# A change to a kernel

A Trainium2 kernel in raw Bass. Each change is traced through the code before it is run; then its result is given, and at the end why.

## The inputs

From the reference program:

~~~python
D_MODEL = 1024
BATCH = 1
SEQ = 512
DEPTH = 4
N_MIXERS = 3
EPS = 1e-6
N_GLA = (DEPTH + 2) // 3
N_SGU = (DEPTH + 1) // 3
N_FOX = DEPTH // 3
GLA_HEADS = 4
GLA_DK = D_MODEL // (2 * GLA_HEADS)
GLA_DV = D_MODEL // GLA_HEADS
GLA_KD = GLA_HEADS * GLA_DK
GLA_VD = GLA_HEADS * GLA_DV
GLA_RANK = 16
GLA_NORMALIZER = 16.0
GLA_CHUNK = 64
GLA_IN = 2 * GLA_KD + 2 * GLA_VD + GLA_RANK
SGU_WIDTH = D_MODEL
SGU_GROUPS = 4
SGU_GDIM = SGU_WIDTH // SGU_GROUPS
SGU_CHUNK = 128
SGU_IN = 3 * SGU_WIDTH
FOX_HEADS = 16
FOX_DH = 64
FOX_AD = FOX_HEADS * FOX_DH
FOX_BLOCK = 128
FOX_IN = 4 * FOX_AD + FOX_HEADS
FORGET_BIAS_INIT = 2.0
DEPTH_2 = 2
N_MIXERS_2 = 2
NEG_INF = -1e30
MIX_WIDTH = D_MODEL
TOK_WIDTH = 3 * MIX_WIDTH // 4
MEM_WIDTH = MIX_WIDTH // 4
DILATED_GROUPS = ((128, 1), (512, 4), (2048, 16))
ATT_HEAD_DIM = 64
ATT_HEADS = TOK_WIDTH // ATT_HEAD_DIM
HEADS_PER_GROUP = ATT_HEADS // len(DILATED_GROUPS)
BAND_BLOCK = 64
REL_BUCKETS = 32
REL_MAX_DIST = 1024
def setup_inputs(seed=0):
    out = dict(first_inputs(seed))
    for name, value in second_inputs(seed + 1).items():
        if name != "x":
            out[name + "_2"] = value
    return out
def setup_inputs(seed=0):
    import zlib
    import numpy as np
    out = dict(_drawn_inputs(seed))
    spreads = {}
    factors = {'fox_b_f': 75.176, 'dn_out_norm_2': 19.72, 'fox_g_q': 3.718, 'fox_g_k': 3.915}
    for name, (base, spread) in spreads.items():
        noise = np.random.default_rng([zlib.crc32(name.encode()), seed]).standard_normal(out[name].shape)
        drawn = base * np.exp(spread * noise) if base else spread * noise
        out[name] = jnp.asarray(drawn.astype(out[name].dtype))
    for name, factor in factors.items():
        out[name] = (out[name] * factor).astype(out[name].dtype)
    return out
~~~

## The kernel

This version passes the check below. Parts that the changes do not touch are left out, as marked.

~~~python
import itertools
from contextlib import ExitStack
import concourse.bass as bass
from concourse import mybir
F32 = mybir.dt.float32
F32R = mybir.dt.float32r
I8 = mybir.dt.int8
BF16 = mybir.dt.bfloat16
ALU = mybir.AluOpType
ACT = mybir.ActivationFunctionType
AX = mybir.AxisListType.X
P = 128
S = 512
TT = S // P
D = 1024
KT = D // P
# ... lines 17 to 22 left out
GH, GDK, GDV = 4, 128, 256
# ... lines 24 to 26 left out
FH, FD = 16, 64
AH, AHG = 12, 4
DILS = (1, 4, 16)
HALF = 64
NBUCKET, MAXDIST = 32, 1024
MH, MD, ML = 4, 64, 256
NH = 6
# ... lines 34 to 36 left out
class Group(dict):
    def __getattr__(self, name):
        return self[name]
    def __setattr__(self, name, value):
        self[name] = value
def program(nc, io, out):
    ctx = ExitStack()
    with ctx:
# ... lines 45 to 50 left out
        PS = ctx.enter_context(nc.psum_tensor("PS", [P, 8, 512], F32))
        x = sb("x", [P, TT, D])
        with nc.sbuf_tensor("hT_a", [P, KT, S], F32) as hT_a, nc.sbuf_tensor("hT_b", [P, KT, S], F32) as hT_b:
            pass
        hT_hi = sb("hT_hi", [P, KT, S], F32R)
        hT_lo = sb("hT_lo", [P, KT, S], F32R)
        with nc.sbuf_tensor("w_raw", [P, NS, CK, BW], F32) as w_raw:
# ... lines 58 to 67 left out
        eps = sb("eps", [P, 1])
        identr = sb("identr", [32, 32], F32R)
# ... lines 70 to 80 left out
        ps_evac = sem("ps_evac")
# ... lines 82 to 87 left out
        def then_dve(ins):
            own["dve"] += 1
            ins.then_inc(dve_own, 1)
            nc.vector.wait_ge(dve_own, own["dve"])
# ... lines 92 to 157 left out
        def dve_feed(upto):
            for n in range(fed.dve, min(upto + 1, len(chunks))):
                m = width(n)
                nc.vector.wait_ge(w_hidone, n + 1)
                nc.vector.tensor_tensor(w_lo[:, n % NS, :, 0:m], w_raw[:, n % NS, :, 0:m],
                                        w_hi[:, n % NS, :, 0:m].bitcast(F32), ALU.subtract).then_inc(w_lodone, 1)
# ... lines 164 to 170 left out
        def form_pass(form, n, c, k, a_hi, a_lo, start, stop):
            if form[0] == "T":
                _, bank, at = form
# ... lines 174 to 176 left out
            _, bank, order, t, at, m = form
# ... lines 178 to 210 left out
        def small_dve(n, m):
# ... lines 212 to 215 left out
            nc.vector.tensor_tensor(small_lo[:, :, 0:m], small_raw[:, :, 0:m],
                                    small_hi[:, :, 0:m].bitcast(F32), ALU.subtract).then_inc(small.split, 1)
# ... lines 218 to 239 left out
        def vcol(name, at=0, n=KT):
# ... lines 241 to 262 left out
        def act_loads():
            at = 0
            for src, n in vec_src:
                nc.scalar.dma_start(vrows[at:at + n, :], src).then_inc(vec_landed, 16)
# ... lines 267 to 308 left out
        def dve_setup():
            nc.vector.memset(eps[:], EPS).then_inc(vcols_done, 1)
# ... lines 311 to 319 left out
        def act_bands():
            nc.scalar.wait_ge(vecT_done, 2)
            nc.scalar.activation(band.rows[:], PS[0:AHG, 4:7, :], ACT.Copy).then_inc(band_rows, 1)
            nc.scalar.wait_ge(band_rows, 1)
            nc.scalar.dma_start(scr_rows.rearrange("(g h) n -> h g n", h=AHG), band.rows[:]).then_inc(band_flat, 16)
# ... lines 325 to 347 left out
        start = region("start", xn=([P, TT, D],), mod=([P, 4, 4 * BW],), pad=([P, 2, BW],), tabs=([NBUCKET + 1, 3, 512],),
                       rows=([AHG, 3, 512],), table=([NBUCKET + 1, AH],))
# ... lines 350 to 450 left out
        def pre_act_rows(q, xw, src, nt):
            for t in range(nt):
# ... lines 453 to 455 left out
                nc.scalar.activation(q.st[:, 8 + t:9 + t], q.st[:, t:t + 1], ACT.Sqrt, bias=eps[:]).then_inc(q.pre.sd, 1)
        def pre_act_cols(q, scale, nt, place):
            for k in range(KT):
# ... lines 459 to 462 left out
                nc.scalar.activation(hf[:, k % 2, 0:nt * P], place(k), ACT.Identity, scale=scale[:, k:k + 1],
                                     bias=0.0).then_inc(q.pre.hf, 1)
# ... lines 465 to 469 left out
        def pre_dve_cols(q, a_hi, a_lo, nt):
            for k in range(KT):
                nc.vector.wait_ge(q.pre.hf, q.kb + k + 1)
                then_dve(nc.vector.tensor_copy(a_hi[:, k, :], hf[:, k % 2, 0:nt * P]))
                nc.vector.tensor_tensor(a_lo[:, k, :], hf[:, k % 2, 0:nt * P], a_hi[:, k, :].bitcast(F32),
                                        ALU.subtract).then_inc(q.pre.split, 1)
# ... lines 476 to 589 left out
        def trans_act(cur, nxt, L):
            a = nc.scalar
            n0 = TT * L
            def squares(t):
# ... lines 594 to 600 left out
                a.activation(stat[:, 28 + t:29 + t], stat[:, 16 + t:17 + t], ACT.Sqrt, bias=eps[:]).then_inc(trans.sd, 1)
            def xsquares(t):
# ... lines 603 to 609 left out
                a.activation(stat[:, 8 + t:9 + t], stat[:, t:t + 1], ACT.Sqrt, bias=eps[:]).then_inc(trans.sdx, 1)
            def spread(t):
# ... lines 612 to 616 left out
                for k in range(KT):
                    ins = a.activation(tmp[:, k * P:(k + 1) * P], PS[:, 2 * t + k // 4, (k % 4) * P:(k % 4 + 1) * P],
                                       ACT.Identity, scale=nxt.scale[:, k:k + 1],
                                       bias=nxt.bias[:, k:k + 1] if nxt.bias is not None else 0.0)
# ... lines 621 to 655 left out
        def trans_dve(cur, nxt, L):
# ... lines 657 to 675 left out
            def split(t):
# ... lines 677 to 680 left out
                v.tensor_tensor(hT_lo[:, :, ts], th, hT_hi[:, :, ts].bitcast(F32), ALU.subtract).then_inc(trans.sp, 1)
# ... lines 682 to 712 left out
        def gla_layer(i, j):
# ... lines 714 to 717 left out
            r = region(f"gla{j}", qT=([P, GH, S],), kT=([P, GH, S],), v=([P, TT, D],), szT=([P, KT, S],),
                       b=([P, GH, S],), E=([P, 2, S],),
                       AT=([P, TT, P],), QX=([P, S],), KXT=([P, TT, P],), St=([P, 3, GDV],), o=([P, TT, GDV],),
# ... lines 721 to 864 left out
            def act():
# ... lines 866 to 871 left out
                a.activation(r.qT[:], PS[:, 4:8, :], ACT.Copy, scale=float(GDK) ** -0.5).then_inc(ps_evac, 1)
# ... lines 873 to 880 left out
                a.activation(z_, z_, ACT.Ln, bias=1.0).then_inc(q.lab, 1)
# ... lines 882 to 894 left out
                def squares(g):
# ... lines 896 to 899 left out
                    a.activation(stat[:, 44:48], stat[:, 40:44], ACT.Sqrt, bias=eps[:]).then_inc(q.rstd, 1)
# ... lines 901 to 935 left out
            def pool():
                p = nc.gpsimd
                pool_mod(i + 1, 28)
                for h, g in heads:
                    p.wait_ge(q.b_done, g + 1)
                    bt = b_(h).rearrange("p (t s) -> p t s", t=TT)
                    for l in range(NE):
# ... lines 943 to 945 left out
                        if h == 0 and l == 1:
                            p.wait_ge(q.e, NE * g + 1)
                            p.wait_ge(q.b_done, g + 3)
                            p.memset(r.AT[:], 0.0).then_inc(q.at0, 1)
                            p.wait_ge(q.at0, j + 1)
                        e = r.E[:, c % 2, :]
                        if l == 0:
                            p.tensor_tensor(e.rearrange("p (t s) -> p t s", t=TT),
                                            bt[:, :, P - 1:P].to_broadcast([P, TT, P]), bt, ALU.subtract).then_inc(q.e, 1)
# ... lines 955 to 960 left out
                        p.tensor_tensor(ev[:, :, 0, :], ref, bv[:, :, 0, :], ALU.subtract).then_inc(q.e, 1)
# ... lines 962 to 966 left out
            def dve():
# ... lines 968 to 1003 left out
                def operand(h):
                    v.wait_ge(w_used, Z1.last + 1)
                    v.wait_ge(q.szd, KT * j + 2 * h + 2)
                    for k in (2 * h, 2 * h + 1):
                        then_dve(v.tensor_copy(hT_hi[:, k, :], r.szT[:, k, :]))
                        v.tensor_tensor(hT_lo[:, k, :], r.szT[:, k, :], hT_hi[:, k, :].bitcast(F32), ALU.subtract).then_inc(q.os, 1)
                for h, g in heads:
                    def copy_level(l):
                        c = NE * g + l
                        v.wait_ge(*((q.pe_e, c + 1) if l else (q.dg, g + 1)))
                        mask = ident[:].bitcast(mybir.dt.int32) if l == 0 else lvl[:, l - 1, :]
# ... lines 1015 to 1070 left out
        def sgu_layer(i, j):
# ... lines 1072 to 1100 left out
            def pe():
                t_ = nc.tensor
                def mix(k):
                    for c in range(TT):
                        mm = t_.matmul(PS[:, 4 + (k + 2) % 4, c * P:(c + 1) * P], r.v[:, c, k * P:(k + 1) * P],
                                       r.wsT[:, k * P // SGD, :], start=True, stop=True)
                    mm.then_inc(q.mix, 1)
                def part(b, c0, c1):
                    for c in range(c0, c1):
                        t_.wait_ge(w_lodone, b.first + c + 1)
                        for form in T_forms(b):
                            for k in range(CK):
                                mm = form_pass(form, b.first + c, c, k, hT_hi, hT_lo, c == 0 and k == 0, c == b.n - 1 and k == CK - 1)
                        mm.then_inc(w_used, 1)
                def finish():
                    pe_mod(i + 1, (0, 1, 2))
                q.mid = finish
                pe_block(V1, tok_forms(V1), hT_hi, hT_lo)
                t_.wait_ge(ps_evac, V0.ev)
                part(U0, 0, 2)
                t_.wait_ge(ps_evac, V1.ev)
                t_.wait_ge(q.ws_masked, 1)
                for g in range(SG):
                    mm = t_.transpose(PS[:, 4, g * P:(g + 1) * P], r.ws[:, g, :], ident[:])
                mm.then_inc(q.wsT, 1)
                part(U0, 2, 4)
                t_.wait_ge(ps_evac, U0.ev)
                part(Z0, 0, 2)
                t_.wait_ge(q.wsTd, 1)
                t_.matmul(PS[:, 5, :], ones[:], r.wsT[:].rearrange("p g t -> p (g t)"), start=True, stop=True).then_inc(q.wsT, 1)
                part(Z0, 2, 4)
                t_.wait_ge(q.vn, TT)
                t_.wait_ge(q.cst, 1)
                for k in range(4):
                    mix(k)
                pe_block(U1, T_forms(U1), hT_hi, hT_lo)
                t_.wait_ge(q.gated, 4)
                for k in range(4, KT):
                    mix(k)
                pe_block(Z1, T_forms(Z1), hT_hi, hT_lo)
                t_.wait_ge(q.gated, KT)
            def act():
                a = nc.scalar
                for n, b in enumerate(wb):
                    act_feed(ahead(b))
                    a.wait_ge(w_used, b.last + 1)
                    src = PS[:, bank_set(b):bank_set(b) + 4, :]
                    if b in (V0, V1):
                        a.activation(r.v[:, :, n * BW:(n + 1) * BW], src, ACT.Gelu_apprx_tanh).then_inc(ps_evac, 1)
                    elif b in (U0, U1):
                        f = 0 if b is U0 else 4
                        a.activation(r.usT[:, f:f + 4, :], src, ACT.Gelu_apprx_tanh).then_inc(ps_evac, 1)
                    else:
                        if b is Z1:
                            a.wait_ge(q.us, 1)
                        a.activation(r.zt[:], src, ACT.Silu).then_inc(ps_evac, 1)
                    if b is V1:
                        a.wait_ge(q.st_done, 1)
                        a.activation(r.rs[:], r.mv[:, :, 1], ACT.Sqrt).then_inc(q.lsd, 1)
            def pool():
                def mask():
# ... lines 1162 to 1165 left out
            def dve():
# ... lines 1167 to 1191 left out
                for t in range(TT):
                    vt = r.v[:, t, :]
                    v.tensor_scalar(vt, vt, r.mv[:, t, 0:1], r.mv[:, t, 1:2], ALU.subtract, ALU.mult).then_inc(q.vn, 1)
# ... lines 1195 to 1222 left out
                for k in range(KT):
# ... lines 1224 to 1229 left out
                    v.tensor_tensor(hT_lo[:, k, :], u, hT_hi[:, k, :].bitcast(F32), ALU.subtract).then_inc(q.os, 1)
# ... lines 1231 to 1233 left out
        lens = sig("lens", "sq sum root rows nrm")
        su = sig("su", "sc ttr ex scl pt pts pv po")
        fox_s = sig("fox", "cols lz f1 F_done flat FR0 FR1 FR2 FR3 cm cmb bones")
        def norm_heads(base, n_tiles, per, bank, banks, sums, sq, tile, gain, rows_at, spread):
            nr = per * n_tiles
            W = P // per
            rr, rhi, rlo = (z[0:nr] for z in rows_at)
            def pe():
                t_ = nc.tensor
                for n in range(n_tiles):
                    t_.wait_ge(lens.sq, base.sq + n + 1)
                    t_.matmul(PS[0:nr, bank, :], sums[:, nr - per * n:2 * nr - per * n], sq(n), start=n == 0,
                              stop=n == n_tiles - 1).then_inc(lens.sum, 1)
                t_.wait_ge(lens.rows, base.rows + 1)
                for n in range(n_tiles):
                    if n >= 2:
                        t_.wait_ge(lens.nrm, base.nrm + n - 1)
                    t_.matmul(PS[:, banks[n % 2], :], spread(n), rhi, start=True, stop=False)
                    t_.matmul(PS[:, banks[n % 2], :], spread(n), rlo, start=False, stop=True).then_inc(lens.sum, 1)
            def act(src):
                for n in range(n_tiles):
                    if n >= 2:
                        nc.scalar.wait_ge(lens.sum, base.sum + n - 1)
                    nc.scalar.activation(sq(n), src(n), ACT.Square, scale=float(W) ** -0.5 if per == 2 else 1.0).then_inc(lens.sq, 1)
                nc.scalar.wait_ge(lens.sum, base.sum + n_tiles)
                nc.scalar.activation(rr, PS[0:nr, bank, :], ACT.Sqrt, bias=eps[0:nr]).then_inc(lens.root, 1)
            def dve():
                v = nc.vector
                v.wait_ge(lens.root, base.root + 1)
                then_dve(v.reciprocal(rr, rr))
                then_dve(v.tensor_copy(rhi, rr))
                v.tensor_tensor(rlo, rr, rhi.bitcast(F32), ALU.subtract).then_inc(lens.rows, 1)
                for n in range(n_tiles):
                    v.wait_ge(lens.sum, base.sum + n_tiles + n + 1)
                    v.scalar_tensor_tensor(out=tile(n), in0=tile(n), scalar=gain(n), in1=PS[:, banks[n % 2], :],
                                           op0=ALU.mult, op1=ALU.mult).then_inc(lens.nrm, 1)
            return Group(pe=pe, act=act, dve=dve)
        def fox_layer(i, j):
# ... lines 1272 to 1277 left out
            NP = FH // 2
            r = region(f"fox{j}", qT=([P, KT, S],), kT=([P, KT, S],), v=([P, TT, D],), szT=([P, KT, S],),
                       FR=([P, 4, S],), cm=([P, P],),
                       mask=([P, P], BF16), unit=([P, P], BF16), sums=([P, 4 * FH],), gains=([P, 8],),
# ... lines 1282 to 1287 left out
            nh = norm_heads(Group(sq=0, sum=0, root=0, rows=0, nrm=0), 2 * NP, 2, 4, (4, 7), r.sums,
# ... lines 1289 to 1327 left out
            def pe():
# ... lines 1329 to 1339 left out
                def scores(u):
                    for u2 in (u, u + 1):
                        h, t = units[u2]
                        rows = slice(FD * (h % 2), FD * (h % 2) + FD)
                        if u2 == 0:
                            t_.wait_ge(q.nrm, 2 * NP)
# ... lines 1346 to 1349 left out
                    for u2 in (u, u + 1):
                        t_.matmul(PS[:, u2 % 3, t * P:n], r.unit[:], r.mask[:], start=False, stop=True).then_inc(q.sc, 1)
# ... lines 1352 to 1359 left out
                def values(u):
# ... lines 1361 to 1365 left out
                    for k in range(t + 1):
                        for u2 in (u, u + 1):
                            h = units[u2][0]
                            rows = slice(FD * (h % 2), FD * (h % 2) + FD)
# ... lines 1370 to 1383 left out
            def act():
                a = nc.scalar
                for n, b in zip(kinds, wb):
                    act_feed(ahead(b))
                    a.wait_ge(w_used, b.last + 1)
                    src = PS[:, bank_set(b):bank_set(b) + 4, :]
                    if n < 4:
                        a.activation((r.qT, r.kT)[n // 2][:, 4 * (n % 2):4 * (n % 2) + 4, :], src, ACT.Copy).then_inc(ps_evac, 1)
                    elif n < 6:
                        a.activation(r.v[:, :, (n - 4) * BW:(n - 3) * BW], src, ACT.Copy).then_inc(ps_evac, 1)
                    else:
                        a.activation(r.szT[:, 4 * (n - 6):4 * (n - 5), :], src, ACT.Silu).then_inc(ps_evac, 1)
                a.wait_ge(ps_evac, wb[-1].ev)
                a.wait_ge(m_used, NMC * (i + 1))
                a.wait_ge(small.mm, 2)
                a.wait_ge(q.cols, 80)
                z, bf = r.FR[0:FH, 0, :], r.gains[0:FH, 2:3]
                then_act(a.activation(z, PS[0:FH, 1, :], ACT.Abs, bias=bf))
                then_act(a.activation(z, z, ACT.Exp, scale=-1.0))
                a.activation(z, z, ACT.Ln, bias=1.0).then_inc(q.lz, 1)
                nh.act(lambda n: (r.qT, r.kT)[n % 2][:, n // 2, :])
                def evac(u):
                    h, t = units[u]
                    a.wait_ge(q.pt, u + 1)
                    if u >= 2:
                        a.wait_ge(q.pv, u - 1)
                    a.activation(PT[:, u % 2, 0:(t + 1) * P], PS[:, 3 + u % 2, 0:(t + 1) * P], ACT.Copy).then_inc(q.pts, 1)
                for u, (h, t) in enumerate(units):
                    a.wait_ge(q.ttr, u + 1)
                    p = pb(u)[:, 0:(t + 1) * P]
                    a.activation(p, p, ACT.Exp, scale=-1.0, bias=r.st[:, u % 3, 0:1], accum_out=r.st[:, u % 3, 1:2]).then_inc(q.ex, 1)
                    if u >= 1:
                        evac(u - 1)
                evac(len(units) - 1)
# ... lines 1418 to 1429 left out
            def dve():
# ... lines 1431 to 1449 left out
                v.tensor_copy(r.mask[:], r.cm[:]).then_inc(q.cmb, 1)
# ... lines 1451 to 1459 left out
                def gate(k):
# ... lines 1461 to 1463 left out
                    v.tensor_tensor(hT_lo[:, k, :], hf[:, k % 2, :], hT_hi[:, k, :].bitcast(F32), ALU.subtract).then_inc(q.os, 1)
# ... lines 1465 to 1480 left out
        grow = Group(landed=sem("grow_landed"))
# ... lines 1482 to 1495 left out
        def softmax_units(units, u0, s0, p0, buf):
# ... lines 1497 to 1500 left out
            def pe(gate, late=None, between=None):
                t_ = nc.tensor
                def scores(w):
                    if w.u >= 3:
                        t_.wait_ge(su.ttr, w.u - 2)
                    t_.matmul(PS[:, w.u % 3, 0:w.n], w.q, w.k, start=True, stop=True).then_inc(su.sc, 1)
                def turn(w):
                    t_.wait_ge(*((su.scl, w.norm_n) if w.norm else (su.ex, w.u + 1)))
                    if w.u >= 2:
                        t_.wait_ge(su.pts, w.u - 1)
                    for k in range(w.n // P):
                        mm = t_.transpose(PS[:, 3 + w.u % 2, k * P:(k + 1) * P], Pb[:, w.u % 3, k * P:(k + 1) * P], ident[:])
                    mm.then_inc(su.pt, 1)
                def values(w):
                    t_.wait_ge(su.pts, w.u + 1)
                    if w.first and w.pair >= 2:
                        t_.wait_ge(su.po, w.pair - 1)
                    nk = w.n // P
                    for k in range(nk):
                        mm = t_.matmul(PS[w.rows, 5 + w.pair % 2, w.t * P:(w.t + 1) * P], w.v[k],
                                       PT[:, w.u % 2, k * P:(k + 1) * P], start=k == 0, stop=k == nk - 1)
                    mm.then_inc(su.pv, 1)
                for s in gate:
                    t_.wait_ge(*s)
                for w in units[0:2]:
                    scores(w)
                for u in range(0, len(units) + 2, 2):
                    for w in units[u + 2:u + 4]:
                        scores(w)
                    if u == 0 and late:
                        t_.wait_ge(*late)
                    for w in units[max(u - 2, 0):u]:
                        values(w)
                    if between:
                        between(u)
                        between(u + 1)
                    for w in units[u:u + 2]:
                        turn(w)
            def act(out_view, between=None):
                a = nc.scalar
                def evac(w):
                    a.wait_ge(su.pt, w.u + 1)
                    if w.u >= 2:
                        a.wait_ge(su.pv, w.u - 1)
                    a.activation(PT[:, w.u % 2, 0:w.n], PS[:, 3 + w.u % 2, 0:w.n], ACT.Copy).then_inc(su.pts, 1)
                def take(w):
                    a.wait_ge(su.pv, w.u + 1)
                    dst, src = out_view(w, PS[:, 5 + w.pair % 2, :])
                    a.activation(dst, src, ACT.Copy).then_inc(su.po, 1)
                for u, w in enumerate(units):
                    a.wait_ge(su.ttr, w.u + 1)
                    p = Pb[:, w.u % 3, 0:w.n]
                    a.activation(p, p, ACT.Exp, scale=-1.0, bias=w.nm, accum_out=w.den).then_inc(su.ex, 1)
                    if u >= 1:
                        evac(units[u - 1])
                    if u >= 2 and units[u - 2].last:
                        take(units[u - 2])
                    if between:
                        between(u)
                evac(units[-1])
                if units[-2].last:
                    take(units[-2])
                take(units[-1])
            def dve(between=None):
                v = nc.vector
                def scale(w):
                    if not w.norm:
                        return
                    v.wait_ge(su.ex, w.u + 1)
                    then_dve(v.reciprocal(w.rd, w.den))
                    p = Pb[:, w.u % 3, 0:w.n]
                    v.tensor_scalar(p, p, w.rd, None, ALU.mult).then_inc(su.scl, 1)
                for u, w in enumerate(units):
                    v.wait_ge(su.sc, w.u + 1)
                    if w.u >= 3:
                        v.wait_ge(su.pt, w.u - 2)
                    v.tensor_tensor_reduce(out=Pb[:, w.u % 3, 0:w.n], in0=PS[:, w.u % 3, 0:w.n], in1=w.bias, scale=-1.0,
                                           scalar=-NEG, op0=ALU.add, op1=ALU.min, accum_out=w.nm).then_inc(su.ttr, 1)
                    if u >= 1:
                        scale(units[u - 1])
                    if between:
                        between(u)
                scale(units[-1])
            return Group(pe=pe, act=act, dve=dve)
        def memory_units(r):
            units = []
            for pair in range(MH // 2):
                for t, e in itertools.product(range(TT), range(2)):
                    h = 2 * pair + e
                    rows = slice(MD * e, MD * e + MD)
# ... lines 1591 to 1598 left out
        def att_layer(l):
# ... lines 1600 to 1636 left out
            for pair in range(AH // 2):
                for t, e in itertools.product(range(TT), range(2)):
                    h = 2 * pair + e
                    g, hh = h // AHG, h % AHG
                    rows = slice(64 * e, 64 * e + 64)
                    if g == 0:
                        lo, hi = max(t - 1, 0), min(t + 2, TT)
                        k = r.qk[rows, 6 + h // 2, lo * P:hi * P]
                        bias = r.B0[:, hh, (lo - t + 1) * P:(hi - t + 1) * P]
                        tiles = range(lo, hi)
                    else:
                        k = ORDER[g](r.qk[rows, 6 + h // 2, :], t)
                        bias = (r.B1, r.B2)[g - 1][:, hh, :]
# ... lines 1650 to 1682 left out
            def pe():
# ... lines 1684 to 1743 left out
                def between(u):
# ... lines 1745 to 1761 left out
            def act():
# ... lines 1763 to 1801 left out
                def between(u):
# ... lines 1803 to 1817 left out
            def dve():
# ... lines 1819 to 1853 left out
                def gate(n):
# ... lines 1855 to 1859 left out
                    v.tensor_tensor(hT_lo[:, n, :], hf[:, n % 2, :], hT_hi[:, n, :].bitcast(F32), ALU.subtract).then_inc(q.os, 1)
                def between(u):
# ... lines 1862 to 1872 left out
                for n in (6, 7):
                    v.wait_ge(su.po, n + 1)
                    then_dve(v.tensor_copy(hT_hi[:, n, :], r.oT[:, n, :]))
                    v.tensor_tensor(hT_lo[:, n, :], r.oT[:, n, :], hT_hi[:, n, :].bitcast(F32), ALU.subtract).then_inc(q.os, 1)
            return Group(q=q, load=load, pe=pe, act=act, pool=pool, dve=dve)
        ffn_s = sig("ffn", "sg hid")
        def ffn_layer(l, m):
# ... lines 1880 to 1895 left out
            def pe():
                for b in wb[1:]:
                    pe_block(b, T_forms(b), hT_hi, hT_lo)
            def act():
                a = nc.scalar
                for n, b in enumerate(wb):
                    act_feed(ahead(b))
                    a.wait_ge(w_used, b.last + 1)
                    if n:
                        a.wait_ge(ps_evac, wb[n - 1].ev)
                    dst, src = evac_pair(b, 0, 2, r.sg[:])
                    a.activation(dst, src, ACT.Silu).then_inc(q.sg, 1)
            def pool():
                pool_gain(l, io["norm_ffn_post_2"][m:m + 1])
            def dve():
                v = nc.vector
                for n, b in enumerate(wb):
                    dve_feed(ahead(b))
                    v.wait_ge(q.sg, NB * m + n + 1)
                    if m + n:
                        v.wait_ge(q.hid, NB * m + n)
                    dst, src = evac_pair(b, 2, 4, hf)
                    v.tensor_tensor(dst, evac_pair(b, 0, 2, r.sg[:])[0], src, ALU.mult).then_inc(ps_evac, 1)
                    v.wait_ge(ps_evac, b.ev)
                    hi = r.hi[:, 2 * n:2 * n + 2, :]
                    then_dve(v.tensor_copy(hi, hf[:]))
                    v.tensor_tensor(r.lo[:, 2 * n:2 * n + 2, :], hf[:], hi.bitcast(F32), ALU.subtract).then_inc(q.hid, 1)
            return Group(q=q, load=load, pe=pe, act=act, pool=pool, dve=dve)
        def overlays(stack, common, *sets):
# ... lines 1925 to 1928 left out
            for shapes in sets:
                with ExitStack() as e2:
                    out.append(Group(**make(e2, shapes)))
            e.close()
            return out
        def dn_layer(l):
            q = sig("dn", "conv gdve gact gcol mask gr prep eg D Dx nt at "
                    "vte qg ti head root ve rm free")
            q.nrm = lens.nrm
            UN = FH * TT + AH * TT + 2 * MH * TT
            B = Group(xm=UN, pc=UN, xe=UN, te=UN, tm=UN, ym=UN, ve=0, sd=FH * TT + 2 * MH * TT,
                                rm=0, vm=0, sm=AH // 2, rr=AH // 2, os=KT * (DEPTH + 1), kte=0)
            q.xm, q.pc, q.xe, q.te, q.tm, q.ym = su.sc, su.ttr, su.ex, su.pts, su.pt, su.pv
            q.sd = su.scl
            q.vm, q.sm, q.rr, q.os, q.kte = att_s.bandm, att_s.wrow, att_s.wb, operand_split, att_s.bands
            q.st = stat
            L0 = 2 * (FH // 2)
            norm_front(q, l)
            HP = NH
            NL = len(LEVELS)
            r, f_, m_, d_ = overlays(
                "dn", dict(qkvT=([P, 3 * HP, S],), szT=([P, HP, S],), oT=([P, 2, S],), low=([P, TT, 24],),
                           par=([P, 2, 12],), z=([P, TT, 12],), g=([P, TT, 12],), beta=([P, TT, 12],), nbeta=([P, TT, 12],),
                           G=([P, 2, TT, NH],), nE=([P, 2, TT, NH],), L=([P, TT, 12],), eL=([P, TT, 12],),
                           kd=([P, TT, 12],), eps=([P, 1],), tri=([P, 2, P],), cm=([P, 2, P],), zr=([P, P], F32R), sums=([P, 4 * NH],)),
                dict(xn=([P, 2, D],), raw=([P, 2, D],)),
                dict(hi=([P, KT, ML], F32R), lo=([P, KT, ML], F32R), qm=([P, 2, S],), mk=([P, 2, ML],), mv=([P, 2, ML],), zero=([P, ML],), P=([P, 3, ML],),
                     PT=([P, 2, ML],), mst=([P, 4, 4],)),
                dict(v=([P, 2, S],), TT=([P, 2, 2, S],), AT=([P, 2, 2, S],), qg=([P, 2, S],), ks=([P, 2, S],),
                     W=([P, S],), eb=([P, S],), S=([P, 2, P],), r=([P, 2, P],), vn=([P, 2, P],), sq=([P, S],), rt=([P, TT],)))
            NTs, Ms = (d_.W[:], hT_a[:, 5, :]), (hT_b[:, 4, :], hT_b[:, 5, :])
            Tms, XZ = (hT_a[:, 6:8, :], hf), hT_b[:, 6:8, :]
            decay = lambda n, d: hT_a[:, 4, :] if d else Ms[n % 2]
# ... lines 1962 to 1971 stand in the diff
            kinds = (5, 0, 1, 2, 3, 4, 6)
            wb = [add_block(w, [(0, 5 * BW, BW)], halves=True)] + project(w, [BW * c for c in range(5)]) + \
                 [add_block(w, [(0, 3096, 256)])]
            kv = add_block(io["mem_w_kv_2"][1], [(0, 0, BW)])
            ob = add_out(io["dn_w_out_2"][0])
            q.ins, q.ob, q.halves, q.tok = wb, ob, True, None
            q.modulated, q.scale, q.bias = None, vcol("mix_pre", KT), None
            q.a_hi, q.a_lo, q.out_ready = hT_hi, hT_lo, None
            q.grow, q.g_ready = grow.row, (grow.landed, 16 * (l - DEPTH + 1))
            g_small = w.rearrange("(k p) n -> p k n", p=P)[:, :, 3072:3096]
            mu = memory_units(m_)
            mem = softmax_units(mu, FH * TT + AH * TT + MH * TT, FH * TT + MH * TT, 8, Group(P=m_.P, PT=m_.PT, st=None))
# ... lines 1984 to 1989 left out
            def mixed(a, lv, c, n=1):
                s = LEVELS[lv]
                at = a[:, 0, c * P:(c + 1) * P]
                chunk = [[P, n]] if n > 1 else []
                return bass.AP(at.tensor, at.offset, [list(at.ap[0])] + chunk + [[2 * s, P // (2 * s)], [S + s, 2], [1, s]])
# ... lines 1995 to 1998 left out
            def invert_pe(h, lv, hop):
                t_ = nc.tensor
                g = hop % 2
                TTh, Tm, NT, M = d_.TT[:, h % 2], Tms[h % 2], NTs[h % 2], Ms[h % 2]
# ... lines 2003 to 2047 left out
            def sums_pe(k):
                t_ = nc.tensor
                t_.wait_ge(q.root, 3 * k + 1)
# ... lines 2051 to 2054 left out
            def spread_pe(k):
                t_ = nc.tensor
                t_.wait_ge(q.root, 3 * k + 3)
# ... lines 2058 to 2068 left out
            def recur_pe(h, c, hop):
                t_ = nc.tensor
                for d in range(2):
# ... lines 2072 to 2074 left out
                    if hop == 0:
                        if c == 0 and d == 0:
                            if h:
                                t_.wait_ge(q.root, 3 * h - 1)
# ... lines 2079 to 2081 left out
                        if c:
                            t_.wait_ge(q.sd, B.sd + j + 1)
                            t_.matmul(PS[:, 4 + d, 0:P], r.qkvT[:, HP + h, cc], d_.S[:, d, :], start=True, stop=True).then_inc(q.rm, 1)
                            qg = r.qkvT[:, h, cc] if d == 0 else d_.qg[:, h % 2, cc]
                            t_.matmul(PS[:, 6, cc], d_.S[:, d, :], qg, start=False, stop=False)
                    elif hop == 1:
                        if c:
                            t_.wait_ge(q.rr, B.rr + j + 1)
                        elif d == 0:
                            t_.wait_ge(q.pc, joined(h, NL - 1, 1))
                            t_.wait_ge(q.at, 2 * h + 2)
                            t_.wait_ge(q.kte, B.kte + h + 1)
                        rhs = d_.r[:, d, :] if c else d_.v[:, h % 2, cc]
                        t_.matmul(PS[:, 4 + d, P:2 * P], d_.TT[:, h % 2, 1 - d, cc], rhs, start=True, stop=True).then_inc(q.vm, 1)
                    else:
                        t_.wait_ge(q.ve, B.ve + i + 1)
                        if c < TT - 1:
                            kd = r.qkvT[:, 2 * HP + h, cc] if d == 0 else d_.ks[:, h % 2, cc]
                            t_.matmul(PS[:, 4 + d, 2 * P:3 * P], kd, d_.vn[:, d, :], start=True, stop=True).then_inc(q.sm, 1)
                        mm = t_.matmul(PS[:, 6, cc], d_.vn[:, d, :], d_.AT[:, h % 2, d, cc], start=False, stop=c == TT - 1 and d == 1)
                        if c == TT - 1 and d == 1:
                            mm.then_inc(q.head, 1)
            def pe():
                t_ = nc.tensor
                for n, b in list(zip(kinds, wb))[1:]:
                    forms = T_forms(b) if n < 6 else [("T", bank_set(b) + j, j * P) for j in range(2)]
                    pe_block(b, forms, hT_hi, hT_lo)
                t_.wait_ge(ps_evac, wb[-1].ev)
                small_project(3, 24)
                t_.wait_ge(small.read, 1)
                for t in range(TT):
                    mm = t_.transpose(PS[:, 0, 32 * t:32 * t + 24], gateT[:, t * P:(t + 1) * P], ident[0:24, 0:24])
                mm.then_inc(small.turned, 1)
                pre_pe(mq, [(small.read, 2)], 2, wide)
                s = bank_set(kv)
# ... lines 2117 to 2131 stand in the diff
                t_.wait_ge(q.nrm, L0 + 2 * NH)
                for m in range(2):
                    products_pe(0, m)
                rows_pe(0, 0)
                upright_pe(0)
                rows_pe(0, 1)
                for h in range(NH + 1):
                    n = h + 1
                    for lv in range(1, NL):
                        for hop in range(4):
                            if h < NH:
# ... lines 2143 to 2149 left out
                            if n < NH:
# ... lines 2151 to 2157 left out
                        if n < NH:
# ... lines 2159 to 2167 left out
            def act():
# ... lines 2169 to 2182 left out
                        dst, src = evac_pair(b, 0, 4, r.szT[:, 2:6, :])
                        a.activation(dst, src, ACT.Silu).then_inc(ps_evac, 1)
                    else:
                        a.activation(m_.qm[:], PS[:, s:s + 2, :], ACT.Copy, scale=0.125).then_inc(ps_evac, 1)
                a.wait_ge(q.gdve, 2)
                beta = r.low[:].rearrange("p t (d k h) -> p t d k h", d=2, k=2)
                a.activation(r.beta[:].rearrange("p t (d h) -> p t d h", d=2), beta[:, :, :, 1, :], ACT.Sigmoid)
                then_act(a.activation(r.g[:], r.z[:], ACT.Abs))
                then_act(a.activation(r.g[:], r.g[:], ACT.Exp, scale=-1.0))
                a.activation(r.par[:, 0, :], r.par[:, 0, :], ACT.Exp)
                a.activation(r.g[:], r.g[:], ACT.Ln, bias=1.0).then_inc(q.gact, 1)
# ... lines 2194 to 2210 stand in the diff
                    if n:
                        a.wait_ge(q.qg, 2 * n)
                    a.activation(d_.eb[:] if d else ajunk[:], PS[:, 7, :], ACT.Exp).then_inc(q.eg, 1)
                    a.activation(decay(n, d), decay(n, d), ACT.Exp).then_inc(q.Dx, 1)
                def values_act(n):
                    a.wait_ge(q.prep, 4 * n + 3)
                    a.activation(d_.v[:, n % 2, :], PS[:, 5, :], ACT.Copy).then_inc(q.vte, 1)
                def upright_act(n):
                    a.wait_ge(q.tm, B.tm + n + 1)
                    a.wait_ge(q.at, 2 * n + 1)
                    a.activation(Ms[n % 2], PS[:, 7, :], ACT.Copy).then_inc(q.te, 1)
                def keys_act(n):
                    a.wait_ge(q.prep, 4 * n + 4)
                    for d in range(2):
                        kd = (r.qkvT[:, 2 * HP + n, :], d_.ks[:, n % 2, :])[d]
                        for c in range(TT):
                            ins = a.activation(kd[:, cs(c)], PS[:, 5, cs(c)], ACT.Identity,
                                               scale=r.kd[:, c, NH * d + n:NH * d + n + 1])
                    ins.then_inc(q.kte, 1)
                def recur_act(k, step):
                    for d in range(2):
                        c = step if d == 0 else TT - 1 - step
                        a.wait_ge(q.vm, B.vm + (TT * k + step) * 2 + d + 1)
                        a.activation(d_.vn[:, d, :], PS[:, 4 + d, P:2 * P], ACT.Identity,
                                     scale=r.beta[:, c, NH * d + k:NH * d + k + 1]).then_inc(q.ve, 1)
# ... lines 2236 to 2240 left out
                for h in range(NH + 1):
                    n = h + 1
                    for lv in range(1, NL):
# ... lines 2244 to 2258 left out
                        if h and lv == 6:
                            a.wait_ge(q.head, 3 * h - 1)
                            a.activation(d_.rt[:], PS[:, 6, 0:TT], ACT.Sqrt, scale=1.0 / P, bias=r.eps[:]).then_inc(q.root, 1)
                        if h and lv == TT:
# ... lines 2263 to 2265 left out
                            a.activation(d_.sq[:], PS[:, 6, :], ACT.Square).then_inc(q.root, 1)
            def pool():
# ... lines 2268 to 2275 left out
                p.memset(m_.mst[:], 0.0).then_inc(q.mask, 1)
# ... lines 2277 to 2279 left out
                ins.then_inc(q.mask, 1)
                for d, sgn in ((0, 1), (1, -1)):
# ... lines 2282 to 2285 left out
                    p.affine_select(out=r.cm[:, d, :], in_=r.cm[:, d, :], compare_op=ALU.is_ge, fill=NEG, base=0,
                                    pattern=[[sgn, P]], channel_multiplier=-sgn).then_inc(q.mask, 1)
                p.wait_ge(su.po, 10)
                for n in range(NH):
# ... lines 2290 to 2297 left out
                    elif n == 0:
                        p.wait_ge(q.nrm, L0 + 1)
# ... lines 2300 to 2304 left out
                    p.wait_ge(q.nrm, L0 + 2 * n + 1)
                    p.tensor_tensor(d_.qg[:, n % 2, :], d_.eb[:], r.qkvT[:, n, :], ALU.mult).then_inc(q.qg, 1)
# ... lines 2307 to 2309 left out
            def dve():
                v = nc.vector
                small_dve(3, 24)
                step = 0
                for n, b in zip(kinds, wb):
# ... lines 2315 to 2319 left out
                    for tap in (2, 0, 1, 3, 4):
                        o = tap - CONV // 2
                        lo, hi = max(0, -o), S - max(0, o)
                        for j in range(tiles):
# ... lines 2324 to 2329 left out
                            else:
                                v.wait_ge(q.conv, step - tiles + 1)
                                ins = v.scalar_tensor_tensor(out=dst, in0=src, scalar=wc, in1=dst, op0=ALU.mult, op1=ALU.add)
                            ins.then_inc(q.conv, 1)
                            step += 1
# ... lines 2335 to 2341 left out
                for d in range(2):
                    v.tensor_tensor(r.z[:, :, NH * d:NH * d + NH], r.low[:, :, 12 * d:12 * d + NH],
                                    r.par[:, 1:2, NH * d:NH * d + NH].to_broadcast([P, TT, NH]), ALU.add).then_inc(q.gdve, 1)
                then_dve(v.memset(r.sums[:], 0.0))
                v.memset(r.sums[:, 2 * NH:2 * NH + 1], 1.0)
# ... lines 2347 to 2350 left out
                v.scalar_tensor_tensor(out=r.g[:], in0=r.g[:], scalar=-1.0, in1=r.par[:, 0:1, :].to_broadcast([P, TT, 12]),
                                       op0=ALU.mult, op1=ALU.mult).then_inc(q.gdve, 1)
                pre_dve_rows(mq, mem_raw, 2)
                pre_dve_cols(mq, m_.hi, m_.lo, 2)
                dve_feed(ahead(kv))
                v.wait_ge(q.gcol, 1)
                v.tensor_copy(r.G[:].rearrange("p d t h -> p (d t h)"), PS[:, 7, 0:48])
                then_dve(v.tensor_copy(r.L[:].rearrange("p t h -> p (t h)"), PS[:, 7, 48:96]))
                for d in range(2):
                    ins = v.tensor_tensor(r.kd[:, :, NH * d:NH * d + NH], r.L[:, :, NH * d:NH * d + NH], r.G[:, d, :, :], ALU.subtract)
# ... lines 2361 to 2368 stand in the diff
                    v.wait_ge(q.gr, 2 * n + d + 1)
                    for c in range(TT):
                        ins = v.scalar_tensor_tensor(out=decay(n, d)[:, cs(c)], in0=PS[:, 7, cs(c)],
                                                     scalar=r.G[:, d, c, n:n + 1], in1=r.cm[:, d, :],
                                                     op0=ALU.subtract, op1=ALU.add)
                    ins.then_inc(q.D, 1)
                def weigh_dve(n, d):
                    W = NTs[n % 2]
                    v.wait_ge(q.Dx, 2 * n + d + 1)
                    for c in range(TT):
                        if d == 0:
                            ins = v.tensor_scalar(W[:, cs(c)], decay(n, 0)[:, cs(c)], r.nbeta[:, c, n:n + 1], None, ALU.mult)
                        else:
                            ins = v.scalar_tensor_tensor(out=W[:, cs(c)], in0=decay(n, 1)[:, cs(c)],
                                                         scalar=r.nbeta[:, c, NH + n:NH + n + 1], in1=W[:, cs(c)],
# ... lines 2384 to 2388 left out
                def queries_dve(n):
                    v.wait_ge(q.prep, 4 * n + 2)
                    for d in range(2):
                        v.tensor_tensor(d_.AT[:, n % 2, d, :], decay(n, d), PS[:, 4, :], ALU.mult).then_inc(q.at, 1)
                def neighbours_dve(n, side):
                    mask = lvl[:, 0, :].rearrange("p (b h) -> p b h", h=2).unsqueeze(1).to_broadcast([P, TT, P // 2, 2])
                    if side == 0:
                        v.wait_ge(q.ti, 2 * n + 2)
                        v.wait_ge(q.nt, n + 1)
                        into, off = d_.TT[:, n % 2], NTs[n % 2]
# ... lines 2399 to 2401 left out
                    for e in range(2):
                        rows = into[:, e, :].rearrange("p (c b h) -> p c b h", c=TT, h=2)[:, :, :, e]
# ... lines 2404 to 2406 left out
                def level_dve(h, lv):
                    s = LEVELS[lv]
                    mask = lvl[:, lv, :].rearrange("p (b h s) -> p b h s", h=2, s=s).unsqueeze(1).to_broadcast([P, 2, P // (2 * s), 2, s])
                    for g in range(2):
# ... lines 2411 to 2414 left out
                        v.copy_predicated(mixed(d_.TT[:, h % 2], lv, 2 * g, 2), mask, new[1]).then_inc(q.pc, 1)
                def residual_dve(k, step):
                    for d in range(2):
                        c = step if d == 0 else TT - 1 - step
                        v.wait_ge(q.rm, B.rm + ((TT - 1) * k + step - 1) * 2 + d + 1)
                        v.scalar_tensor_tensor(out=d_.r[:, d, :], in0=PS[:, 4 + d, 0:P], scalar=r.nE[:, d, c, k:k + 1],
                                               in1=d_.v[:, k % 2, cs(c)], op0=ALU.mult, op1=ALU.add).then_inc(q.rr, 1)
                def state_dve(k, step):
                    for d in range(2):
# ... lines 2424 to 2427 left out
                        if step == 0:
                            v.tensor_copy(d_.S[:, d, :], new).then_inc(q.sd, 1)
# ... lines 2430 to 2434 left out
                def gate_dve(k, part):
                    gated = r.szT[:, k, :]
                    if part == 0:
                        v.wait_ge(q.root, 3 * k + 1)
                        v.scalar_tensor_tensor(out=gated, in0=PS[:, 6, :], scalar=conv_cols[:, NCONV - 1:NCONV],
                                               in1=gated, op0=ALU.mult, op1=ALU.mult).then_inc(q.free, 1)
                    elif part == 1:
                        v.wait_ge(q.root, 3 * k + 2)
                        v.reciprocal(d_.rt[:], d_.rt[:]).then_inc(q.root, 1)
# ... lines 2444 to 2447 left out
                    else:
                        v.wait_ge(q.free, 2 * k + 2)
                        then_dve(v.tensor_copy(hT_hi[:, k, :], gated))
                        v.tensor_tensor(hT_lo[:, k, :], gated, hT_hi[:, k, :].bitcast(F32), ALU.subtract).then_inc(q.os, 1)
# ... lines 2452 to 2491 left out
                for n in range(2):
                    then_dve(v.tensor_copy(hT_hi[:, 6 + n, :], r.oT[:, n, :]))
                    v.tensor_tensor(hT_lo[:, 6 + n, :], r.oT[:, n, :], hT_hi[:, 6 + n, :].bitcast(F32), ALU.subtract).then_inc(q.os, 1)
# ... lines 2495 to 2543 left out
def onehot_tables():
    import numpy as np
    out = np.zeros((len(DILS), NBUCKET + 1, 512), np.float32)
    for g, dil in enumerate(DILS):
        for c in range(512):
            r = c - 255
            step = max(dil // 4, 1)
# ... lines 2551 to 2578 left out
~~~

## The check

Each version is built for the chip and then run in the instruction-level simulator with its race detector on. The run must end, and the outputs must be finite and agree with the reference within bounds. A version can fail by a data race, a semaphore race, a deadlock, NaN or inf, wrong values, a read of memory that it has not written, or a refusal by the build. The simulator fills memory that was never written with NaN and refuses most reads of bytes that still belong to an earlier tile.

## Change 1, to the kernel above

~~~diff
--- before.py
+++ after.py
@@ -1962,10 +1962,46 @@
             q.xn = region("dnx", xn=([P, TT, D],)).xn
             mem_raw, mem_n = f_.raw[:], f_.xn[:]
             tile = lambda n: r.qkvT[:, HP * (n % 2) + n // 2, :]
-            nh = norm_heads(Group(sq=L0, sum=2 * L0, root=1, rows=1, nrm=L0), 2 * NH, 1, 2, (0, 1), r.sums,
-                            lambda n: d_.AT[:, 0, n % 2, :], tile, lambda n: 1.0 if n % 2 else float(P) ** -0.5,
-                            (d_.TT[:, 0, 0, :], hT_hi[:, 5, :], hT_lo[:, 5, :]),
-                            lambda n: identr[0:2 * NH, n:n + 1].to_broadcast([2 * NH, P]))
+            square = lambda n: (hT_a, hT_b)[n // KT][:, n % KT, :]
+            rr, rhi, rlo = hT_b[0:2 * NH, 6, :], hT_hi[0:2 * NH, 5, :], hT_lo[0:2 * NH, 5, :]
+            NM = 7
+            spread_bank = lambda n: 7 if n < NM else (n - NM) % 2
+            def lengths_pe():
+                t_ = nc.tensor
+                for n in range(2 * NH):
+                    t_.wait_ge(lens.sq, L0 + n + 1)
+                    t_.matmul(PS[0:2 * NH, 2, :], r.sums[:, 2 * NH - n:4 * NH - n], square(n), start=n == 0,
+                              stop=n == 2 * NH - 1).then_inc(lens.sum, 1)
+            def normed_pe(n):
+                t_ = nc.tensor
+                t_.wait_ge(lens.rows, 2)
+                if 0 < n < NM or n >= NM + 2:
+                    t_.wait_ge(lens.nrm, L0 + (n if n < NM else n - 1))
+                for m, z in enumerate((rhi, rlo)):
+                    mm = t_.matmul(PS[:, spread_bank(n), :], identr[0:2 * NH, n:n + 1].to_broadcast([2 * NH, P]), z,
+                                   start=m == 0, stop=m == 1)
+                mm.then_inc(lens.sum, 1)
+            def squares_act():
+                for n in range(2 * NH):
+                    nc.scalar.activation(square(n), tile(n), ACT.Square).then_inc(lens.sq, 1)
+            def lengths_act():
+                nc.scalar.wait_ge(lens.sum, 2 * L0 + 2 * NH)
+                nc.scalar.activation(rr, PS[0:2 * NH, 2, :], ACT.Sqrt, bias=eps[0:2 * NH]).then_inc(lens.root, 1)
+            def lengths_dve():
+                v = nc.vector
+                v.wait_ge(lens.root, 2)
+                then_dve(v.reciprocal(rr, rr))
+                then_dve(v.tensor_copy(rhi, rr))
+                v.tensor_tensor(rlo, rr, rhi.bitcast(F32), ALU.subtract).then_inc(lens.rows, 1)
+            def normed_dve(n):
+                nc.vector.wait_ge(lens.sum, 2 * L0 + 2 * NH + n + 1)
+                nc.vector.scalar_tensor_tensor(out=tile(n), in0=tile(n), scalar=1.0 if n % 2 else float(P) ** -0.5,
+                                               in1=PS[:, spread_bank(n), :], op0=ALU.mult, op1=ALU.mult).then_inc(lens.nrm, 1)
+            def between_units(step):
+                def at(u):
+                    if u % 2 == 0 and 2 <= u < 2 * NM + 2:
+                        step(u // 2 - 1)
+                return at
             gateT = m_.P[0:24, 0:2, :].rearrange("p a s -> p (a s)")
             mq = mem_norm(1, mem_raw, mem_n)
             w = io["dn_w_in_2"][0]
@@ -2117,15 +2153,17 @@
                 t_.wait_ge(mem_x.hf, 2 * KT)
                 pe_block(kv, [("T", s, 0), ("T", s + 1, P), ("tok", s + 2, NAT, 0, 256, 256), ("tok", s + 3, NAT, 1, 256, 256)],
                          m_.hi, m_.lo, [(mem_x.split, KT + CK * c + CK) for c in range(KT // CK)])
+                t_.wait_ge(q.gdve, 3)
+                lengths_pe()
                 t_.wait_ge(ps_evac, kv.ev)
-                t_.wait_ge(q.gdve, 3)
                 t_.wait_ge(q.mask, 4)
                 for d in range(2):
                     t_.matmul(PS[:, 7, 24 * d:24 * d + 24], r.tri[:, d, :], r.g[:, :, NH * d:NH * d + NH], start=True, stop=True)
                 t_.matmul(PS[:, 7, 48:96], ones[:], r.g[:], start=True, stop=True).then_inc(q.gcol, 1)
-                mem.pe([(q.mask, 4)])
+                mem.pe([(q.mask, 4), (lens.root, 2)], between=between_units(normed_pe))
                 t_.wait_ge(su.po, 10)
-                nh.pe()
+                for n in range(NM, 2 * NH):
+                    normed_pe(n)
                 t_.wait_ge(q.gdve, 4)
                 decay_pe(0, 0)
                 decay_pe(0, 1)
@@ -2194,17 +2232,18 @@
                 pre_act_rows(mq, lambda t: (mem_x.landed, 64), mem_raw, 2)
                 pre_act_cols(mq, vcol("mem_norm", KT), 2, wide)
                 act_feed(ahead(kv))
+                squares_act()
                 a.wait_ge(w_used, kv.last + 1)
                 s = bank_set(kv)
                 a.activation(m_.mk[:], PS[:, s:s + 2, 0:ML], ACT.Copy)
                 a.activation(m_.mv[:], PS[:, s + 2:s + 4, 0:ML], ACT.Copy).then_inc(ps_evac, 1)
+                lengths_act()
                 a.wait_ge(q.gdve, 4)
                 a.activation(r.eL[:], r.L[:], ACT.Exp)
                 a.activation(r.nE[:], r.G[:], ACT.Exp)
                 a.activation(r.kd[:], r.kd[:], ACT.Exp).then_inc(q.gact, 1)
                 mem.act(lambda w, src: (r.oT[:, w.local_pair, :], src))
                 a.wait_ge(su.po, 10)
-                nh.act(tile)
                 def decay_act(n, d):
                     a.wait_ge(q.gr, 2 * n + d + 1)
                     a.wait_ge(q.D, 2 * n + d + 1)
@@ -2361,8 +2400,10 @@
                 ins.then_inc(q.gdve, 1)
                 v.wait_ge(q.gact, 2)
                 v.tensor_scalar(r.nE[:], r.nE[:], -1.0, None, ALU.mult).then_inc(q.gdve, 1)
-                mem.dve()
-                nh.dve()
+                lengths_dve()
+                mem.dve(between_units(normed_dve))
+                for n in range(NM, 2 * NH):
+                    normed_dve(n)
                 v.wait_ge(q.gdve, 5)
                 v.wait_ge(q.nrm, L0 + 2 * NH)
                 def decay_dve(n, d):
~~~

### Trace

1. Hunks in order.
- Hunk 1 drops the `norm_heads` call. `square(n)` becomes hT_a[0..7] and hT_b[0..3], `rr` moves to hT_b[6], and `rhi`/`rlo` stay in hT_hi[5]/hT_lo[5]. Spread banks are 7 for n<7, then 0/1. Semaphores are lens.sq, sum, root, rows and nrm.
- Hunk 2 (PE) puts `lengths_pe` (bank 2) after the kv block and before `ps_evac, kv.ev`, with the gdve 3 wait ahead of it. mem.pe gains the gate (lens.root, 2) and a `between`. Tiles 7..11 come after su.po 10.
- Hunk 3 (ACT) puts the squares before the kv evacuation and the Sqrt after it, and removes `nh.act`.
- Hunk 4 (DVE) runs `lengths_dve` before mem.dve, tiles 0..6 inside it and tiles 7..11 after it.

2. Aliasing. hT_a and hT_b are allocated and freed just before hT_hi and hT_lo, which have the same sizes, so hT_a lies on hT_hi and hT_b on hT_lo. Is the projection input still being read when ACT writes the squares? PE's readers are the wb blocks and `small_project(3, 24)`. ACT has passed `a.wait_ge(q.gdve, 2)`. Those increments come from the DVE adds on r.low, which derive from the transposed output of small_project. The kv block reads m_.hi and m_.lo. PE's last hT reads therefore precede the squares.

3. Aliasing among the new buffers. square(5) is hT_a[5], the bytes of rhi. rhi is written by DVE after `lens.root` 2, and ACT's Sqrt waits lens.sum 2*16+12 = 44, so all twelve length matmuls have read their squares. rlo is hT_b[5] and rr is hT_b[6]; the squares reach only hT_b[3]. No overlap is left open.

4. Inputs of the squares. tile(n) is r.qkvT slots 0..11, filled by the conv work. DVE's convs precede its gdve increments. Any ACT write before the `then_act` pair is ordered by that own-semaphore wait, since ScalarE is strict FIFO. The evacuation lines between 2169 and 2182 are not printed; a write to qkvT there would be ACT work ahead of that wait.

5. Stationary `r.sums`. The memset to 0 and the column of ones (index 12) are on DVE before gdve 3, and PE now waits gdve 3 before `lengths_pe`. The slice for n=0 is 12:24 with the one at position 0; for n=5 it is 7:19, position 5; for n=11 it is 1:13, position 11. Output rows are 0:12, with start at n=0 and stop at n=11.

6. Does bank 2 still hold kv results, since `lengths_pe` runs before `ps_evac, kv.ev`? The body of bank_set is left out. The printed lines give evidence: PE waits `wb[-1].ev` before the gate transposes into bank 0, and the bank 7 matmuls come after kv.ev. With seven wb blocks alternating, wb[6] takes banks 0..3 and kv takes 4..7, which fits both waits. The `wide` placement is unseen too, but PE waits `mem_x.hf, 2 * KT` before kv, so ACT's reads of those columns are over. On this evidence bank 2 is free, with some doubt remaining.

7. Counters. Fox used sq 16, sum 32, root 1, rows 1 and nrm 16. Here sq waits are 17..28, length sums 33..44, root 2, rows 2, spread sums 45..56 and nrm 17..28. In normed_pe only the second matmul increments, one per tile, matching `2 * L0 + 2 * NH + n + 1`.

8. Scores also use bank 2 (u%3). The new gate (lens.root, 2) holds PE until ACT has read the lengths. Turns use 3/4 and values 5/6, so bank 7 is otherwise idle during mem. The earlier readers of bank 7 are kv's evacuation and DVE's G and L copies; normed_pe(0) waits rows 2, which DVE issues after its waited L copy.

9. Trips of `between`. PE calls it with u = 0,1,2,...,17; the steps taken are u=2,4,...,14, giving n=0..6. DVE calls it with u=0..15 and takes the same seven. normed_pe(1) waits nrm 17, normed_pe(3) waits 19, normed_pe(6) waits 22: each is the previous tile's multiply, so bank 7 is never rewritten under a reader.

10. Can this deadlock? Take n=3: PE in trip u=8 issues scores 10 and 11. Score 11 needs ttr of local unit 8. DVE reaches ttr 8 after normed_dve(2), placed after unit 6, which needs normed_pe(2) from PE trip u=6, already issued. ttr 8 also needs turn 5, from trip 4. PE's values 6 and 7 need ACT's evac 7, reached after exp 8, which needs ttr 8 and the earlier turns. normed_pe(3) then waits for a multiply DVE has already passed.
First trip: normed_pe(0) waits rows 2, issued before mem.dve. Last: normed_pe(6) in trip 14 needs normed_dve(5) after unit 12. No cycle appears.

11. Before mem: ACT's squares wait on nothing new, PE's lengths follow kv, and ACT's Sqrt follows the kv evacuation. DVE waits gcol, which PE issues after lengths and without waiting for root. ACT waits gdve 4 after the Sqrt. Those waits form a chain, not a loop.

12. Tail tiles. After su.po 10, n=7 takes bank 0 and n=8 bank 1, both last read by finished score reductions. n=9 waits nrm 24, so tile 7 is done; n=11 waits 26, so tile 9 is done. decay_pe then writes bank 7, whose last reader is normed_dve(6), count 23; PE passed 24 at n=9. That closes the new hazard the bank choice creates.

13. Overwrites after the norm. decay, NTs and Ms reuse hT_a[4,5] and hT_b[4,5]. DVE's `v.wait_ge(q.nrm, L0 + 2 * NH)` comes first, after all readers of rhi and rlo. In-place writes of tile(n) follow all squares through root. The Pool queue's first qkvT use still waits su.po 10 and then nrm.

14. Operand rules. The multiply has one PSUM input and SBUF output; the Sqrt reads PSUM and writes fp32 SBUF; the spread matmuls keep F32R on both sides with N=512, one bank. rr and rhi/rlo both start at partition 0. The Trainium skill's PSUM page ("PSUM — Partial Sum Buffer") requires two engines to be kept apart by bank and quadrant; bank 7 is guarded in both directions by sum and nrm.

15. Weighing. No certain fault was met. The riskiest new access is the bank 2 length accumulation before kv's evacuation, supported by the `wb[-1].ev` wait before bank 0 and the kv.ev wait before bank 7. The next is decay_pe's write of bank 7, closed by the nrm wait in `n >= NM + 2`. The forecast is a pass, with remaining risk of a bank 2 race in unseen lines.

Verdict before the run: it passes the check (chance of passing: 83 in 100).

### Result

The version passed the check.

## Why change 1 passed

A near version failed with a data race:

~~~text
PsumBankConflict: PSUM bank conflict (core 0): Activation READ(PS) and the earlier PE WRITE(PS) both use PSUM bank 6, partitions 0-31, and nothing orders them: the earlier instruction is PE instruction #8419 and engine Activation is only synchronized with PE instructions through #8418.
Prior Instruction I-14925 :  PE Matmult wait:S[lens_sq]>=17 out=[dt.float32@PS_set+3072:[[4096, 12], [1, 512]]] in=[dt.float32@hT_a_set:[[4096, 128], [1, 512]], dt.float32@dn_sums_set+12:[[24, 128], [1, 12]]] start_tensor_calc=True stop_tensor_calc=False tile_size=(128, 32) tile_position=(0, 0)  update:S[lens_sum]++1
[cut]
~~~

From that version to this one:

~~~diff
--- before.py
+++ after.py
@@ -1971,5 +1971,5 @@
                 for n in range(2 * NH):
                     t_.wait_ge(lens.sq, L0 + n + 1)
-                    t_.matmul(PS[0:2 * NH, 6, :], r.sums[:, 2 * NH - n:4 * NH - n], square(n), start=n == 0,
+                    t_.matmul(PS[0:2 * NH, 2, :], r.sums[:, 2 * NH - n:4 * NH - n], square(n), start=n == 0,
                               stop=n == 2 * NH - 1).then_inc(lens.sum, 1)
             def normed_pe(n):
@@ -1987,5 +1987,5 @@
             def lengths_act():
                 nc.scalar.wait_ge(lens.sum, 2 * L0 + 2 * NH)
-                nc.scalar.activation(rr, PS[0:2 * NH, 6, :], ACT.Sqrt, bias=eps[0:2 * NH]).then_inc(lens.root, 1)
+                nc.scalar.activation(rr, PS[0:2 * NH, 2, :], ACT.Sqrt, bias=eps[0:2 * NH]).then_inc(lens.root, 1)
             def lengths_dve():
                 v = nc.vector
~~~

The easiest place to break was the length sum, which now runs on PE before `t_.wait_ge(ps_evac, kv.ev)`. At that point ACT may not yet have issued its kv evacuation: `squares_act()` stands ahead of `a.wait_ge(w_used, kv.last + 1)`. That evacuation reads `PS[:, s:s + 2, 0:ML]` and `PS[:, s + 2:s + 4, 0:ML]`, and nothing orders the length matmuls after it.

The near version put the sums in `PS[0:2 * NH, 6, :]`. Its message shows a PE write waiting `S[lens_sq]>=17`, which is n=0, against an Activation read of bank 6 that was synchronized only through the preceding PE instruction. The read is likely the `m_.mv` copy. The message does not print it, but with s=4 it covers banks 6 and 7.

This version writes and reads `PS[0:2 * NH, 2, :]`, outside banks 4 to 7, so the missing order does not matter. The bank is handed over by `lens.sum` 44 to ACT's Sqrt and by the `(lens.root, 2)` gate to the memory scores, which use bank 2.

The rule that two engines need an order within a bank and quadrant comes from the message and from the PSUM skill page. Chip behaviour: not run.

The trace in hindsight. The forecast was right, and step 6 decided it: bank 2 before kv's evacuation was named as the riskiest access. It rested on an inference about `bank_set`, whose body is left out; the near message supports its "kv takes 4..7" by placing an unordered Activation read in bank 6. The doubt about bank 2 is settled for the simulator.

Step 13 is slightly false: "decay, NTs and Ms reuse hT_a[4,5] and hT_b[4,5]". `NTs` is `(d_.W[:], hT_a[:, 5, :])`, so its first slot is `d_.W`; the conclusion is unaffected.

Recounted and correct: sum 44, spreads 45..56, nrm 17..28, tiles 0..6 at u=2..14, and the tail waits 24 and 26. Steps 2 and 4 leaned partly on left-out lines (`small_project`, the evacuations and convolutions).

To carry over. When a matmul group is moved ahead of the wait for an earlier block's evacuation, list every bank that evacuation reads and check that the moved group's bank is outside them, then check who hands that bank to its next user.
